# A change to a kernel

A Trainium2 kernel in Tile. Each change is traced through the code before it is run; then its result is given, and at the end why.

## The inputs

From the reference program:

~~~python
D_MODEL = 1024
BATCH = 1
SEQ = 512
DEPTH = 1
HGRN_HEADS = 8
HGRN_DK = 128
HGRN_DV = D_MODEL // HGRN_HEADS
HGRN_KEY_WIDTH = HGRN_HEADS * HGRN_DK
HGRN_WIDTH = HGRN_HEADS * HGRN_DV
HGRN_CHUNK = 64
HYENA_WIDTH = D_MODEL
HYENA_SHORT = 3
HYENA_BANDS = 16
HYENA_EMB = 1 + 2 * HYENA_BANDS
HYENA_FILTER_HIDDEN = 64
HYENA_MIN_DECAY = -math.log(1e-2) / 1.5
HYENA_MAX_DECAY = -math.log(1e-2) / 0.3
PEER_HEADS = 8
PEER_NKEYS = 128
PEER_EXPERTS = PEER_NKEYS * PEER_NKEYS
PEER_QDIM = 256
PEER_TOPK = 16
PEER_TOKEN_BLOCK = 128
N_BRANCHES = 2
IN_SPLITS = (HGRN_KEY_WIDTH, 2 * HGRN_KEY_WIDTH, 3 * HGRN_KEY_WIDTH,
             3 * HGRN_KEY_WIDTH + HGRN_WIDTH, 3 * HGRN_KEY_WIDTH + 2 * HGRN_WIDTH,
             3 * HGRN_KEY_WIDTH + 2 * HGRN_WIDTH + 3 * HYENA_WIDTH)
IN_COLS = 3 * HGRN_KEY_WIDTH + 2 * HGRN_WIDTH + 3 * HYENA_WIDTH + N_BRANCHES * D_MODEL
RMS_EPS = 1e-6
kernel_name = "hgrn2_hyena_peer_hybrid_block"
~~~

The reference program's inputs, by name, type and shape:

~~~text
x: float32 [1, 512, 1024]
norm_mix_g: float32 [1, 1024]
w_in: float32 [1, 1024, 10240]
hgrn_lb_logits: float32 [2, 1024]
hgrn_norm_g: float32 [1, 128]
hyena_conv_w: float32 [1, 3, 3072]
hyena_conv_b: float32 [1, 3072]
filt_w1: float32 [1, 33, 64]
filt_b1: float32 [1, 64]
filt_freq1: float32 [1, 64]
filt_w2: float32 [1, 64, 64]
filt_b2: float32 [1, 64]
filt_freq2: float32 [1, 64]
filt_w3: float32 [1, 64, 2048]
filt_decay: float32 [1, 2048]
hyena_bias: float32 [1, 1024]
w_branch_a: float32 [1, 1024, 1024]
w_branch_b: float32 [1, 1024, 1024]
w_out: float32 [1, 1024, 1024]
norm_ffn_g: float32 [1, 1024]
peer_w_q: float32 [1, 1024, 2048]
peer_subkeys: float32 [1, 8, 2, 128, 128]
peer_u: float32 [1, 16384, 1024]
peer_v: float32 [1, 16384, 1024]
norm_final_g: float32 [1024]
~~~

## The kernel

This version passes the check below.

~~~python
import math
from contextlib import ExitStack
import numpy as np
import concourse.bass as bass
import concourse.tile as tile
from concourse import mybir
F32 = mybir.dt.float32
F32R = mybir.dt.float32r
I32 = mybir.dt.int32
U32 = mybir.dt.uint32
U8 = mybir.dt.uint8
AF = mybir.ActivationFunctionType
ALU = mybir.AluOpType
AX = mybir.AxisListType
PSUM = bass.MemoryType.PSUM
DRAM = bass.MemoryType.DRAM
P = 128
L = 512
D = 1024
KB = D // P
TB = L // P
HEADS = 8
NK = 128
TOPK = 16
EPS = 1e-6
LEVELS = (128, 64, 32, 16, 8, 4, 2)
PAIRS = [(a, b) for a in range(TOPK) for b in range(TOPK) if (a + 1) * (b + 1) <= TOPK]
NPAIR = len(PAIRS)
NEG = -3.0e38
VEC = {}
_o = 0
for _n, _w in (("g_mix", 8), ("lb0", 8), ("lb1", 8), ("hg", 1), ("cw0", 24), ("cw1", 24), ("cw2", 24),
               ("cb", 24), ("hbias", 8), ("f_b1", 1), ("f_q1", 1), ("f_b2", 1), ("f_q2", 1), ("negt", 4),
               ("kscale", 1)):
    VEC[_n] = (_o, _w)
    _o += _w
NVEC = _o
_c2 = (np.array([2 * math.pi - 6.28125], np.float32).view(np.uint32) & np.uint32(0xFFFFF000)).view(np.float32)[0]
TWO_PI = (6.28125, float(_c2), float(2 * math.pi - 6.28125 - float(_c2)))
PI_IN = float(np.float32(3.1415925))
class Ctx:
    pass
def weave(main, fill, per):
    spent = 0.0
    for c in main:
        spent += c or 0.0
        while spent >= per:
            spent -= per
            next(fill, None)
    for _ in fill:
        pass
def mixed(main, fill, n):
    for i, c in enumerate(main):
        yield c
        if i % n == n - 1:
            next(fill, None)
    yield from fill
def run(gen):
    for _ in gen:
        pass
def split(nc, hi, lo, src, eng=None):
    nc.scalar.copy(hi, src)
    return (eng or nc.vector).tensor_sub(lo, src, hi).ins
def mm3(nc, out, terms, stop=True):
    n = len(terms)
    for i, ((ah, al), (bh, bl)) in enumerate(terms):
        nc.tensor.matmul(out, ah, bh, start=(i == 0), stop=False)
        nc.tensor.matmul(out, ah, bl, start=False, stop=False)
        nc.tensor.matmul(out, al, bh, start=False, stop=(stop and i == n - 1))
def vcol(C, name, i=0, n=1):
    o, w = VEC[name]
    return C.vec[:, o + i : o + i + n]
def log_table(C, after=None):
    if after is None:
        return C.nc.scalar.preload_act_table_set("natural_log_exp_and_others").ins
    with C.tc.issue_after(after):
        return C.nc.scalar.preload_act_table_set("natural_log_exp_and_others").ins
def rstd_from(C, out, ms, scale):
    C.nc.scalar.activation(out, ms, AF.Ln, scale=scale, bias=C.eps)
    C.nc.scalar.activation(out, out, AF.Exp, scale=-0.5)
def load_w(C, src, shape, tag="", eng=None):
    nc = C.nc
    raw = C.wraw.tile(shape, F32, name="wraw" + tag)
    nc.sync.dma_start(raw, src)
    hi = C.whi.tile(shape, F32R, name="whi" + tag)
    lo = C.whi.tile(shape, F32R, name="wlo" + tag)
    split(nc, hi, lo, raw, eng)
    return hi, lo
def proj(C, src, xh, xl, eng=None):
    hi, lo = load_w(C, src, [P, KB, P], eng=eng)
    ps = C.ps_mm.tile([P, L], F32, name="ps_mm")
    mm3(C.nc, ps, [((hi[:, k], lo[:, k]), (xh[:, k], xl[:, k])) for k in range(KB)])
    return ps
def block_kernel(tc, a, stop=None):
    nc = tc.nc
    with ExitStack() as ctx:
        const = ctx.enter_context(tc.tile_pool(name="const", bufs=1))
        ident = const.tile([P, P], F32, name="ident")
        ones = const.tile([P, P], F32, name="ones")
        nc.vector.memset(ones, 1.0)
        vec = const.tile([P, NVEC], F32, name="vec")
        nc.scalar.dma_start(vec, a["vec"])
        nc.scalar.dma_start(ident, a["ident"])
        epsc = const.tile([P, 1], F32, name="epsc")
        nc.vector.memset(epsc, EPS)
        C = Ctx()
        C.nc, C.tc, C.a, C.ident, C.ones, C.vec, C.eps, C.stop = nc, tc, a, ident, ones, vec, epsc, stop
        C.outer = ctx
        dp = ctx.enter_context(tc.tile_pool(name="dram", bufs=1, space=DRAM))
        C.Gd = dp.tile([12, P, P * 32], F32, name="Gd")
        C.hd = dp.tile([L, D], F32, name="hd")
        mh, ml = mixer(C)
        with ExitStack() as pctx:
            peer(C, pctx, mh, ml)
def mixer(C):
    nc, tc, a = C.nc, C.tc, C.a
    wctx = C.wctx = ExitStack()
    C.wraw = wctx.enter_context(tc.tile_pool(name="wraw", bufs=3))
    C.whi = wctx.enter_context(tc.tile_pool(name="whi", bufs=2))
    C.ps_mm = wctx.enter_context(tc.tile_pool(name="ps_mm", bufs=3, space=PSUM))
    C.ps_x = wctx.enter_context(tc.tile_pool(name="ps_x", bufs=5, space=PSUM))
    xctx = ExitStack()
    xp = xctx.enter_context(tc.tile_pool(name="xp", bufs=1))
    xh = xp.tile([P, KB, L], F32R, name="xh")
    xl = xp.tile([P, KB, L], F32R, name="xl")
    with tc.tile_pool(name="norm", bufs=1) as np_, tc.tile_pool(name="norm2", bufs=3) as n2:
        xT = np_.tile([P, KB, L], F32, name="xT")
        ss = C.ps_x.tile([P, L], F32, name="ps_x")
        for k in range(KB):
            nc.sync.dma_start(xT[:, k], a["xT"][:, k])
            sq = n2.tile([P, L], F32, name="sq")
            nc.scalar.activation(sq, xT[:, k], AF.Square)
            nc.tensor.matmul(ss, C.ones, sq, start=(k == 0), stop=(k == KB - 1))
        rs = np_.tile([P, L], F32, name="rs")
        rstd_from(C, rs, ss, 1.0 / D)
        for k in range(KB):
            xn = n2.tile([P, L], F32, name="xn")
            nc.vector.scalar_tensor_tensor(xn, xT[:, k], vcol(C, "g_mix", k), rs, op0=ALU.mult, op1=ALU.mult)
            split(nc, xh[:, k], xl[:, k], xn, nc.gpsimd if k % 2 else None)
    rctx = ExitStack()
    branch = rctx.enter_context(tc.tile_pool(name="branch", bufs=1, side="right"))
    C.yb = mg = branch.tile([P, KB, L], F32, name="yb")
    with ExitStack() as c2:
        hyena(C, c2, xh, xl)
    if C.stop == "hyena":
        nc.sync.dma_start(a["dbg"], C.yb)
    with tc.tile_pool(name="gb", bufs=1) as cp, tc.tile_pool(name="gw", bufs=4) as w2:
        yh = cp.tile([P, KB, L], F32R, name="yh")
        yl = cp.tile([P, KB, L], F32R, name="yl")
        gts = []
        for k in range(KB):
            split(nc, yh[:, k], yl[:, k], C.yb[:, k], nc.gpsimd)
        for db in range(KB + 2):
            if db < KB:
                ps = proj(C, a["w_in"][72 + db], xh, xl)
                gt = w2.tile([P, L], F32, name="gt")
                nc.scalar.activation(gt, ps, AF.Sigmoid)
                gts.append(gt)
            if db >= 2:
                ps = proj(C, a["w_b"][db - 2], yh, yl)
                nc.vector.tensor_mul(mg[:, db - 2], ps, gts[db - 2])
    ap = rctx.enter_context(tc.tile_pool(name="branch_a", bufs=1, side="right"))
    ya = ap.tile([P, KB, L], F32, name="ya")
    ga = ap.tile([P, KB, L], F32, name="ga")
    with ExitStack() as c2:
        hgrn(C, c2, xh, xl, ya, ga)
    if C.stop == "hgrn":
        nc.sync.dma_start(a["dbg"], ya)
    xctx.close()
    C.woctx = ExitStack()
    wo = C.wo = C.woctx.enter_context(tc.tile_pool(name="wo", bufs=1))
    mh = wo.tile([P, KB, L], F32R, name="mgh")
    ml = wo.tile([P, KB, L], F32R, name="mgl")
    C.wos = []
    with tc.tile_pool(name="yah", bufs=1) as yp, tc.tile_pool(name="gwa", bufs=2) as w2:
        yh = yp.tile([P, KB, L], F32R, name="yah")
        yl = yp.tile([P, KB, L], F32R, name="yal")
        for k in range(KB):
            split(nc, yh[:, k], yl[:, k], ya[:, k], nc.gpsimd if k % 2 else None)
        nc.scalar.activation(ga, ga, AF.Sigmoid)
        for db in range(KB):
            ps = proj(C, a["w_a"][db], yh, yl)
            t = w2.tile([P, L], F32, name="gt")
            nc.vector.tensor_mul(t, ps, ga[:, db])
            nc.vector.tensor_add(t, t, mg[:, db])
            split(nc, mh[:, db], ml[:, db], t)
            if db >= 2:
                load_wo(C, wo, db - 2)
    rctx.close()
    return mh, ml
def load_wo(C, pool, c):
    nc = C.nc
    if c % 2 == 0:
        C.wos.append((pool.tile([P, KB, 2 * P], F32R, name=f"woh{c}"), pool.tile([P, KB, 2 * P], F32R, name=f"wol{c}")))
    hi, lo = C.wos[c // 2]
    o = (c % 2) * P
    raw = C.wraw.tile([P, KB, P], F32, name="wraw")
    nc.sync.dma_start(raw, C.a["w_o"][c])
    split(nc, hi[:, :, o : o + P], lo[:, :, o : o + P], raw, nc.gpsimd if c % 2 else None)
def reverse(ap):
    step, n = ap.ap[1]
    return bass.AP(ap.tensor, ap.offset + step * (n - 1), [ap.ap[0], [-step, n]])
def hyena(C, ctx, xh, xl):
    nc, tc, a = C.nc, C.tc, C.a
    cp = ctx.enter_context(tc.tile_pool(name="hyc", bufs=1))
    w2 = ctx.enter_context(tc.tile_pool(name="hyw", bufs=2))
    HC = 256
    FH = 64
    NJ = HC // P
    H = L // 2
    def conv(dst, blk):
        ps = proj(C, a["w_in"][40 + blk], xh, xl, nc.gpsimd if blk % 2 else None)
        nc.scalar.activation(dst, ps, AF.Identity, scale=vcol(C, "cw1", blk), bias=vcol(C, "cb", blk))
        nc.vector.scalar_tensor_tensor(dst[:, 1:], ps[:, : L - 1], vcol(C, "cw0", blk), dst[:, 1:], op0=ALU.mult, op1=ALU.add)
        nc.vector.scalar_tensor_tensor(dst[:, : L - 1], ps[:, 1:], vcol(C, "cw2", blk), dst[:, : L - 1], op0=ALU.mult, op1=ALU.add)
    dft = {}
    hid2 = cp.tile([FH, L], F32, name="hid2")
    alt = cp.tile([1, H + 2], F32R, name="alt")
    altc = cp.tile([P, 1], F32R, name="altc")
    def setup(once):
        for name, w in (("ce", H + 2), ("so", H), ("co", H), ("se", H), ("coT", H), ("soT", H + 2)):
            hi = cp.tile([P, 2, w], F32R, name=name + "h")
            lo = cp.tile([P, 2, w], F32R, name=name + "l")
            for t in range(2):
                raw = once.tile([P, L], F32, name="dftraw", tag="ow", bufs=3)[:, :w]
                nc.scalar.dma_start(raw, a[name][:, t])
                split(nc, hi[:, t], lo[:, t], raw)
            dft[name] = (hi, lo)
        raw = once.tile([P, L], F32, name="dftraw", tag="ow", bufs=3)
        nc.scalar.dma_start(raw[:1, : H + 2], a["alt"])
        nc.scalar.dma_start(raw[:, H + 2 : H + 3], a["altc"])
        nc.scalar.copy(alt, raw[:1, : H + 2])
        nc.scalar.copy(altc, raw[:, H + 2 : H + 3])
        zT = w2.tile([P, L], F32, name="zT", tag="x1")[:33]
        nc.scalar.dma_start(zT, a["zT"])
        fw1 = once.tile([33, FH], F32, name="fw1")
        nc.scalar.dma_start(fw1, a["f_w1"])
        fw2 = once.tile([FH, FH], F32, name="fw2")
        nc.scalar.dma_start(fw2, a["f_w2"])
        def sine_layer(dst, ps, b, q):
            arg = once.tile([P, L], F32, name="arg", tag="ow", bufs=3)[:FH]
            kf = once.tile([P, L], F32, name="kf", tag="ow", bufs=3)[:FH]
            nc.vector.tensor_scalar(arg, ps, vcol(C, b)[:FH], vcol(C, q)[:FH], op0=ALU.add, op1=ALU.mult)
            MAGIC = 1.5 * 2.0**23
            nc.vector.tensor_scalar(kf, arg, 1.0 / (2 * math.pi), MAGIC, op0=ALU.mult, op1=ALU.add)
            nc.vector.tensor_scalar(kf, kf, -MAGIC, None, op0=ALU.add)
            for c in TWO_PI:
                nc.vector.scalar_tensor_tensor(arg, kf, -c, arg, op0=ALU.mult, op1=ALU.add)
            nc.vector.tensor_scalar(arg, arg, PI_IN, -PI_IN, op0=ALU.min, op1=ALU.max)
            nc.scalar.activation(dst, arg, AF.Sin)
        hid1 = w2.tile([P, L], F32, name="hid1", tag="vv")[:FH]
        ps = C.ps_x.tile([P, L], F32, name="ps_x")
        nc.tensor.matmul(ps[:FH], fw1, zT, start=True, stop=True)
        sine_layer(hid1, ps[:FH], "f_b1", "f_q1")
        ps = C.ps_x.tile([P, L], F32, name="ps_x")
        nc.tensor.matmul(ps[:FH], fw2, hid1, start=True, stop=True)
        sine_layer(hid2, ps[:FH], "f_b2", "f_q2")
    def ft(dst, mat, fb, src, mid=None):
        mh, ml = dft[mat]
        sl = slice(fb * P, fb * P + P)
        mm3(nc, dst, [((mh[:, t, sl], ml[:, t, sl]), (src[0][:, t], src[1][:, t])) for t in range(2)], stop=mid is None)
        if mid is not None:
            nc.tensor.matmul(dst, alt[:, sl], mid[0], start=False, stop=False)
            nc.tensor.matmul(dst, alt[:, sl], mid[1], start=False, stop=True)
    def nyquist(dst, src, mid):
        for t in range(2):
            nc.tensor.matmul(dst, altc, src[0][:, t], start=(t == 0), stop=False)
            nc.tensor.matmul(dst, altc, src[1][:, t], start=False, stop=False)
        nc.tensor.matmul(dst, alt[:, 0:1], mid[0], start=False, stop=False)
        nc.tensor.matmul(dst, alt[:, 0:1], mid[1], start=False, stop=True)
    def psum(w=HC):
        return C.ps_x.tile([P, L], F32, name="ps_x")[:, :w]
    def hl(pool, shape, name, **kw):
        tag = kw.pop("tag", name)
        return (pool.tile(shape, F32R, name=name + "h", tag=tag + "h", **kw),
                pool.tile(shape, F32R, name=name + "l", tag=tag + "l", **kw))
    for half in range(D // HC):
        x0 = cp.tile([P, NJ, L], F32, name="x0")
        u = cp.tile([P, NJ, L], F32, name="u")
        us = hl(cp, [P, 2, HC], "us")
        ud = hl(cp, [P, 2, HC], "ud")
        um = hl(cp, [1, HC], "um")
        for j in range(NJ):
            cb = half * NJ + j
            x1 = w2.tile([P, L], F32, name="x1")
            vv = w2.tile([P, L], F32, name="vv")
            conv(x1, 8 + cb)
            conv(vv, 16 + cb)
            uj = u[:, j]
            nc.vector.tensor_mul(uj, vv, x1)
            sd = w2.tile([P, 2, H], F32, name="sd")
            rev = reverse(uj[:, H + 1 :])
            nc.scalar.copy(sd[:, :, 0:1], uj[:, None, 0:1].to_broadcast([P, 2, 1]))
            nc.vector.tensor_add(sd[:, 0, 1:], uj[:, 1:H], rev)
            nc.vector.tensor_sub(sd[:, 1, 1:], uj[:, 1:H], rev)
            pt = psum(L)
            for q in range(2):
                for t in range(2):
                    nc.tensor.transpose(pt[:, (2 * q + t) * P : (2 * q + t + 1) * P], sd[:, q, t * P : t * P + P], C.ident)
            js = slice(j * P, j * P + P)
            for q, dst in enumerate((us, ud)):
                split(nc, dst[0][:, :, js], dst[1][:, :, js], pt[:, q * HC : q * HC + HC].rearrange("p (t c) -> p t c", t=2))
            pm = psum(P)
            nc.tensor.matmul(pm[:1], uj[:, H : H + 1], C.ident, start=True, stop=True)
            split(nc, um[0][:, js], um[1][:, js], pm[:1])
            conv(x0[:, j], cb)
        if half == 0:
            with tc.tile_pool(name="hyo", bufs=1, side="right") as once:
                setup(once)
        fw3 = w2.tile([FH, 2, HC], F32, name="fw3", bufs=1)
        nc.scalar.dma_start(fw3, a["f_w3"].rearrange("f (d c) -> f d c", d=2)[:, :, half * HC : half * HC + HC])
        decb = w2.tile([P, 2, HC], F32, name="decb", bufs=1)
        for dr in range(2):
            o = dr * D + half * HC
            nc.scalar.dma_start(decb[:, dr], a["f_decay"][:, o : o + HC].to_broadcast([P, HC]))
        nc.scalar.activation(decb, decb, AF.Abs)
        pm_ = w2.tile([P, 2, 4, HC], F32, name="pm", bufs=1)
        for t in range(TB):
            win = w2.tile([P, 2, HC], F32, name="win")
            nc.scalar.activation(win, decb, AF.Exp, scale=vcol(C, "negt", t))
            ps = psum(2 * HC)
            for dr in range(2):
                nc.tensor.matmul(ps[:, dr * HC : dr * HC + HC], hid2[:, t * P : t * P + P], fw3[:, dr], start=True, stop=True)
            nc.vector.tensor_mul(win, ps.rearrange("p (d c) -> p d c", d=2), win)
            if t == 0:
                nc.vector.memset(win[0:1, 1], 0.0)
            nc.vector.tensor_add(pm_[:, 0, t], win[:, 0], win[:, 1])
            nc.vector.tensor_sub(pm_[:, 1, t], win[:, 0], win[:, 1])
        mid = []
        for q in range(2):
            m = hl(cp, [1, HC], f"fm{q}")
            split(nc, m[0], m[1], pm_[0:1, q, 2])
            mid.append(m)
        nc.vector.memset(pm_[0:1, :, 2], 0.0)
        fold = []
        for q in range(2):
            fh, fl = hl(cp, [P, 4, HC], f"f{q}")
            for o, op in ((0, ALU.add), (2, ALU.subtract)):
                t_ = w2.tile([P, 2, HC], F32, name="fold")
                nc.vector.tensor_tensor(t_, pm_[:, q, 0:2], pm_[:, q, 2:4], op=op)
                split(nc, fh[:, o : o + 2], fl[:, o : o + 2], t_, nc.gpsimd)
                fold.append((fh[:, o : o + 2], fl[:, o : o + 2]))
        ps_, pd_, ms_, md_ = fold
        kA, kB = [], []
        for fb in range(4):
            odd, b = fb // 2, fb % 2
            ps = psum()
            ft(ps, "co" if odd else "ce", b, pd_ if odd else ps_, None if odd else mid[0])
            k_ = cp.tile([P, HC], F32, name=f"kA{fb}")
            if fb == 0:
                nc.scalar.activation(k_, ps, AF.Identity, scale=vcol(C, "kscale"))
            else:
                nc.scalar.mul(k_, ps, 2.0 / 1024)
            kA.append(k_)
            ps = psum()
            ft(ps, "so" if odd else "se", b, ms_ if odd else md_, mid[1] if odd else None)
            k_ = cp.tile([P, HC], F32, name=f"kB{fb}")
            nc.scalar.mul(k_, ps, 2.0 / 1024)
            kB.append(k_)
        kN = w2.tile([1, HC], F32, name="kN", bufs=1)
        ps = psum()
        nyquist(ps[:1], ps_, mid[0])
        nc.scalar.mul(kN, ps[:1], 1.0 / 1024)
        Yr = hl(cp, [P, 4, HC], "Yr", tag="f0")
        Yi = hl(cp, [P, 4, HC], "Yi", tag="f1")
        for fb in range(4):
            odd, b = fb // 2, fb % 2
            ru = psum()
            ft(ru, "co" if odd else "ce", b, ud if odd else us, None if odd else um)
            su = psum()
            ft(su, "so" if odd else "se", b, us if odd else ud, um if odd else None)
            t1 = w2.tile([P, HC], F32, name="t1")
            t2 = w2.tile([P, HC], F32, name="t2")
            nc.vector.tensor_mul(t1, ru, kA[fb])
            nc.vector.tensor_mul(t2, su, kB[fb])
            nc.vector.tensor_sub(t1, t1, t2)
            split(nc, Yr[0][:, fb], Yr[1][:, fb], t1)
            t3 = w2.tile([P, HC], F32, name="t3", tag="t1")
            t4 = w2.tile([P, HC], F32, name="t4", tag="t2")
            nc.vector.tensor_mul(t3, ru, kB[fb])
            nc.vector.tensor_mul(t4, su, kA[fb])
            nc.vector.tensor_add(t3, t3, t4)
            split(nc, Yi[0][:, fb], Yi[1][:, fb], t3)
        un = psum()
        nyquist(un[:1], us, um)
        yn = w2.tile([1, HC], F32, name="yn", bufs=1)
        nc.vector.tensor_mul(yn, un[:1], kN)
        YN = hl(cp, [1, HC], "YN", tag="fm0")
        split(nc, YN[0], YN[1], yn)
        for j in range(NJ):
            cb = half * NJ + j
            cs = slice(j * P, j * P + P)
            pe = psum(H + 2)
            terms = []
            for b in range(2):
                for Y, fb, mat in ((Yr, b, "ce"), (Yi, 2 + b, "soT")):
                    terms.append(((Y[0][:, fb, cs], Y[1][:, fb, cs]), (dft[mat][0][:, b], dft[mat][1][:, b])))
            mm3(nc, pe, terms, stop=False)
            nc.tensor.matmul(pe, YN[0][:, cs], alt, start=False, stop=False)
            nc.tensor.matmul(pe, YN[1][:, cs], alt, start=False, stop=True)
            po = psum(H)
            terms = []
            for b in range(2):
                for Y, fb, mat in ((Yr, 2 + b, "coT"), (Yi, b, "se")):
                    terms.append(((Y[0][:, fb, cs], Y[1][:, fb, cs]), (dft[mat][0][:, b], dft[mat][1][:, b])))
            mm3(nc, po, terms)
            y = w2.tile([P, L], F32, name="yconv")
            ya_ = w2.tile([P, H], F32, name="yodd")
            nc.scalar.copy(ya_, po)
            nc.vector.tensor_add(y[:, :H], pe[:, :H], ya_)
            nc.vector.tensor_sub(reverse(y[:, H + 1 :]), pe[:, 1:H], ya_[:, 1:])
            nc.scalar.copy(y[:, H : H + 1], pe[:, H : H + 1])
            nc.vector.scalar_tensor_tensor(y, u[:, j], vcol(C, "hbias", cb), y, op0=ALU.mult, op1=ALU.add)
            nc.vector.tensor_mul(C.yb[:, cb], y, x0[:, j])
def hgrn(C, ctx, xh, xl, ya, ga):
    nc, tc, a = C.nc, C.tc, C.a
    cp = ctx.enter_context(tc.tile_pool(name="hgc", bufs=1))
    lb = cp.tile([P, HEADS], F32, name="lb")
    omlb = cp.tile([P, HEADS], F32, name="omlb")
    lbs = cp.tile([P, HEADS], F32, name="lbs")
    mx = cp.tile([P, HEADS], F32, name="lbmx")
    e0 = cp.tile([P, 2, HEADS], F32, name="lbe")
    nc.vector.tensor_max(mx, vcol(C, "lb0", 0, 8), vcol(C, "lb1", 0, 8))
    nc.vector.tensor_sub(e0[:, 0], vcol(C, "lb0", 0, 8), mx)
    nc.vector.tensor_sub(e0[:, 1], vcol(C, "lb1", 0, 8), mx)
    nc.scalar.activation(e0, e0, AF.Exp)
    nc.vector.tensor_add(mx, e0[:, 0], e0[:, 1])
    nc.vector.reciprocal(mx, mx)
    nc.vector.tensor_mul(lb, e0[:, 0], mx)
    nc.vector.tensor_scalar(omlb, lb, -1.0, 1.0, op0=ALU.mult, op1=ALU.add)
    nc.vector.tensor_scalar(lbs, lb, 2.0**-60, None, op0=ALU.max)
    masks = cp.tile([P, len(LEVELS), P], U8, name="masks")
    with tc.tile_pool(name="mskf", bufs=1) as mp:
        mf = mp.tile([P, len(LEVELS), P], F32, name="mf")
        nc.scalar.dma_start(mf, a["masks"])
        nc.vector.tensor_copy(masks, mf)
    smask = cp.tile([P, L], F32, name="smask")
    nc.scalar.dma_start(smask, a["smask"])
    w1 = ctx.enter_context(tc.tile_pool(name="hgw1", bufs=1))
    w2 = ctx.enter_context(tc.tile_pool(name="hgw", bufs=2))
    def ap(t, off, dims):
        base = t[:]
        return bass.AP(base.tensor, base.offset + off, [base.ap[0]] + dims)
    st = {}
    def project(hd):
        raw = w2.tile([P, 4, L], F32, name="raw")
        for j, blk in enumerate((8 + hd, 16 + hd, hd, 32 + hd)):
            ps = proj(C, a["w_in"][blk], xh, xl, nc.gpsimd if j % 2 else None)
            nc.scalar.copy(raw[:, j], ps)
            yield
        st[hd] = [raw]
    def values(hd):
        ps = proj(C, a["w_in"][24 + hd], xh, xl, nc.gpsimd)
        vT = w1.tile([P, L], F32, name="vT")
        nc.scalar.copy(vT, ps)
        pt = C.ps_x.tile([P, L], F32, name="ps_x")
        for t in range(TB):
            nc.tensor.transpose(pt[:, t * P : t * P + P], vT[:, t * P : t * P + P], C.ident)
        vh = w2.tile([P, TB, P], F32, name="vh")
        nc.scalar.copy(vh, pt.rearrange("p (t c) -> p t c", t=TB))
        st[hd].insert(1, vh)
    def gates():
        for db in range(KB):
            ps = proj(C, a["w_in"][64 + db], xh, xl, nc.gpsimd if db % 2 else None)
            nc.scalar.copy(ga[:, db], ps)
            yield
    def sigmoids(hd):
        raw = st[hd][0]
        KQ = w2.tile([P, 3, L], F32, name="KQ")
        sg = w1.tile([P, 2, L], F32, name="sg")
        so = w2.tile([P, 2, L], F32, name="so")
        lf = w1.tile([P, 2, L + 1], F32, name="lf")
        nc.scalar.activation(sg, raw[:, 0:2], AF.Sigmoid)
        nc.scalar.activation(KQ[:, 0::2], raw[:, 0:2], AF.Sigmoid, scale=-1.0)
        nc.scalar.activation(so, raw[:, 2:4], AF.Sigmoid)
        nc.vector.memset(lf[:, :, 0:1], 0.0)
        nc.scalar.activation(lf[:, :, 1:], sg, AF.Ln, scale=omlb[:, hd : hd + 1], bias=lbs[:, hd : hd + 1])
        nc.vector.scalar_tensor_tensor(KQ[:, 1], raw[:, 2], omlb[:, hd : hd + 1], so[:, 0], op0=ALU.mult, op1=ALU.mult)
        nc.gpsimd.tensor_mul(so[:, 1], raw[:, 3], so[:, 1])
        st[hd] += [KQ, so, lf]
    def scores(hd):
        raw, vh, KQ, so, lf = st[hd]
        Z = w1.tile([P, 2, L], F32, name="Z")
        nc.vector.tensor_tensor_scan(Z[:, 0], smask, lf[:, 0, 1:], 0.0, op0=ALU.mult, op1=ALU.add)
        nc.vector.tensor_tensor_scan(Z[:, 1], lf[:, 1, :L], smask, 0.0, op0=ALU.add, op1=ALU.mult)
        sct = w2.tile([P, 4, P], F32, name="sct")
        ksum = w1.tile([P, L], F32, name="ksum")
        nc.gpsimd.tensor_add(ksum, KQ[:, 0], KQ[:, 2])
        pd = C.ps_x.tile([P, L], F32, name="ps_x")
        for c in range(4):
            cs = slice(c * P, c * P + P)
            nc.tensor.matmul(pd[:, cs], ksum[:, cs], KQ[:, 1, cs], start=True, stop=True)
        nc.scalar.copy(sct, pd.rearrange("p (c t) -> p c t", c=4))
        yield 2.0
        for li, m in enumerate(LEVELS):
            hm, nb = m // 2, L // m
            Dt = w2.tile([P, 2, L], F32, name="Dt")
            KM = w2.tile([P, 2, L], F32, name="KM")
            h5 = lambda t: t.rearrange("p d (n s i) -> p d n s i", s=2, i=hm)
            ref = ap(Z, hm - 1, [[L + 1, 2], [m, nb], [0, hm]])
            z5, d5, k5 = h5(Z), h5(Dt), h5(KM)
            q5 = KQ.rearrange("p d (n s i) -> p d n s i", s=2, i=hm)
            nc.vector.tensor_tensor(d5[:, :, :, 0], ref, z5[:, :, :, 0], op=ALU.subtract)
            nc.vector.tensor_tensor(d5[:, :, :, 1], z5[:, :, :, 1], ref, op=ALU.subtract)
            nc.scalar.activation(Dt, Dt, AF.Exp)
            nc.vector.tensor_mul(k5[:, :, :, 0], q5[:, 0:2, :, 0], d5[:, :, :, 0])
            nc.vector.tensor_mul(k5[:, 1, :, 1], q5[:, 1, :, 1], d5[:, 0, :, 1])
            nc.vector.tensor_mul(k5[:, 0, :, 1], q5[:, 2, :, 1], d5[:, 1, :, 1])
            pl = C.ps_x.tile([P, L], F32, name="ps_x")
            for c in range(4):
                cs = slice(c * P, c * P + P)
                nc.tensor.matmul(pl[:, cs], KM[:, 0, cs], KM[:, 1, cs], start=True, stop=True)
            nc.vector.copy_predicated(sct, masks[:, li : li + 1, :].to_broadcast([P, 4, P]),
                                      pl.rearrange("p (c t) -> p c t", c=4))
            yield 3.1
        tot = w1.tile([P, 2, 4], F32, name="tot")
        nc.vector.tensor_copy(tot[:, 0], Z[:, 0, P - 1 :: P])
        nc.vector.tensor_add(tot[:, 1], Z[:, 1, P - 1 :: P], lf[:, 1, P::P])
        edec = w1.tile([P, 2, 4], F32, name="edec")
        nc.scalar.activation(edec, tot, AF.Exp)
        EZ = w1.tile([P, 2, L], F32, name="EZ")
        E0 = w1.tile([P, 2, L], F32, name="E0")
        nc.vector.tensor_tensor(EZ.rearrange("p d (c i) -> p d c i", i=P), tot[:, :, :, None].to_broadcast([P, 2, 4, P]),
                                Z.rearrange("p d (c i) -> p d c i", i=P), op=ALU.subtract)
        nc.scalar.activation(EZ, EZ, AF.Exp)
        nc.scalar.activation(E0, Z, AF.Exp)
        nc.vector.tensor_mul(EZ, KQ[:, 0:2], EZ)
        nc.vector.tensor_mul(E0, KQ[:, 1:3], E0)
        yield 3.5
        S = w1.tile([P, 2, 3, P], F32, name="S")
        for dr in range(2):
            src = EZ[:, 0] if dr == 0 else E0[:, 1]
            pt = C.ps_x.tile([P, L], F32, name="ps_x")
            for j in range(3):
                c = j + dr
                nc.tensor.transpose(pt[:, j * P : j * P + P], src[:, c * P : c * P + P], C.ident)
            KT = w1.tile([P, 3, P], F32, name=f"KT{dr}")
            nc.scalar.copy(KT, pt[:, : 3 * P].rearrange("p (j k) -> p j k", j=3))
            pst = C.ps_x.tile([P, L], F32, name="ps_x")
            for j in range(3):
                c = j + dr
                nc.tensor.matmul(pst[:, j * P : j * P + P], KT[:, j], vh[:, c], start=True, stop=True)
            p3 = pst.rearrange("p (j k) -> p j k", k=P)
            order = (0, 1, 2) if dr == 0 else (2, 1, 0)
            prev = None
            for j in order:
                c = j + dr
                if prev is None:
                    nc.vector.tensor_copy(S[:, dr, j], p3[:, j])
                else:
                    nc.vector.scalar_tensor_tensor(S[:, dr, j], S[:, dr, prev], edec[:, dr, c : c + 1], p3[:, j],
                                                   op0=ALU.mult, op1=ALU.add)
                prev = j
            yield 0.7
        st[hd] += [sct, S, EZ, E0]
    def outputs(hd):
        raw, vh, KQ, so, lf, sct, S, EZ, E0 = st[hd]
        po = C.ps_x.tile([P, L], F32, name="ps_x")
        for c in range(4):
            cs = slice(c * P, c * P + P)
            nc.tensor.matmul(po[:, cs], vh[:, c], sct[:, c], start=True, stop=False)
            if c > 0:
                nc.tensor.matmul(po[:, cs], S[:, 0, c - 1], E0[:, 0, cs], start=False, stop=(c == 3))
            if c < 3:
                nc.tensor.matmul(po[:, cs], S[:, 1, c], EZ[:, 1, cs], start=False, stop=True)
        o2 = w1.tile([P, L], F32, name="o2")
        nc.scalar.activation(o2, po, AF.Square)
        pm = C.ps_x.tile([P, L], F32, name="ps_x")
        nc.tensor.matmul(pm, C.ones, o2, start=True, stop=True)
        rs = w1.tile([P, L], F32, name="hrs")
        rstd_from(C, rs, pm, 1.0 / P)
        nc.vector.tensor_mul(rs, po, rs)
        nc.vector.scalar_tensor_tensor(ya[:, hd], rs, vcol(C, "hg"), so[:, 1], op0=ALU.mult, op1=ALU.mult)
    run(project(0))
    sigmoids(0)
    values(0)
    for hd in range(HEADS):
        last = hd == HEADS - 1
        weave(scores(hd), gates() if last else project(hd + 1), 3.5 if last else 6.0)
        if not last:
            sigmoids(hd + 1)
            values(hd + 1)
        outputs(hd)
def token_rstd(C, pool, src, name):
    nc = C.nc
    junk = pool.tile([P, D], F32, name="junk", bufs=1)
    ms = pool.tile([P, 1], F32, name=name)
    nc.scalar.activation(junk, src, AF.Square, accum_out=ms)
    rstd_from(C, ms, ms, 1.0 / D)
    return ms
GTB = 0
DTB = (1, 2, 3)
ND = len(DTB) * P
T0 = DTB[0] * P
RING = 30
GQ = 32
NG = ND // GQ
GR = 8
def peer(C, ctx, mh, ml):
    nc, tc, a = C.nc, C.tc, C.a
    cp = ctx.enter_context(tc.tile_pool(name="prc", bufs=1, side="right"))
    xh = cp.tile([P, KB, L], F32R, name="pxh")
    xl = cp.tile([P, KB, L], F32R, name="pxl")
    xg = cp.tile([P, D], F32, name="xg")
    gate = cp.tile([P, TB, P], F32, name="gate")
    eid = cp.tile([P, TB, P], F32, name="eid")
    v16 = cp.tile([P, TB, 16, TOPK], F32, name="v16")
    i16 = cp.tile([P, TB, 16, TOPK], U32, name="i16")
    pio = cp.tile([P, NPAIR], F32, name="pio")
    nc.gpsimd.iota(pio, pattern=[[1, NPAIR]], base=0, channel_multiplier=0, allow_small_or_imprecise_dtypes=True)
    iota = cp.tile([P, P], F32, name="iota")
    nc.gpsimd.iota(iota, pattern=[[1, P]], base=0, channel_multiplier=0, allow_small_or_imprecise_dtypes=True)
    gidx = cp.tile([P, P], I32, name="gidx")
    gdot = cp.tile([P, P], F32, name="gdot")
    gw = cp.tile([P, P], F32, name="gw")
    queries(C, mh, ml, xh, xl, xg, v16, i16)
    C.wctx.close()
    if C.stop == "mixer":
        return
    rowctx = ExitStack()
    pu = rowctx.enter_context(tc.tile_pool(name="pu", bufs=2))
    ring = rowctx.enter_context(tc.tile_pool(name="ring", bufs=RING + 2))
    ps_a = ctx.enter_context(tc.tile_pool(name="ps_a", bufs=2, space=PSUM))
    acts = {}
    anchor = [None]
    def act_row(r):
        raw = pu.tile([P, KB, P], F32, name="uraw", bufs=3)
        nc.sync.dma_start(raw, a["uT"][r])
        uh = pu.tile([P, KB, P], F32R, name="uh")
        ul = pu.tile([P, KB, P], F32R, name="ul")
        anchor[0] = split(nc, uh, ul, raw, nc.gpsimd)
        pa = ps_a.tile([P, 512], F32, name="ps_a")
        mm3(nc, pa[:, :ND], [((uh[:, k], ul[:, k]), (xh[:, k, T0 : T0 + ND], xl[:, k, T0 : T0 + ND])) for k in range(KB)])
        g = ring.tile([P, ND], F32, name="gact")
        nc.scalar.activation(g, pa[:, :ND], AF.Gelu_apprx_tanh)
        acts[r] = g
    def act_rows(n):
        for r in range(n):
            act_row(r)
            yield
    with tc.tile_pool(name="slw", bufs=2) as sw, tc.tile_pool(name="gb", bufs=1) as gb, \
            tc.tile_pool(name="go", bufs=3) as go, tc.tile_pool(name="ps_g", bufs=3, space=PSUM) as ps_g:
        def main():
            yield from select(C, sw, DTB[0], v16, i16, gate, eid, pio)
            for k, tb in enumerate(DTB):
                nxt = select(C, sw, (DTB + (GTB,))[k + 1], v16, i16, gate, eid, pio)
                yield from mixed(gates_out(C, gb, go, ps_g, k, tb, gate, eid, iota), nxt, 3)
        weave(main(), act_rows(RING), 3.8)
        if C.stop == "select":
            nc.sync.dma_start(a["dbg2"][:, 0], gate)
            nc.sync.dma_start(a["dbg2"][:, 1], eid)
    pv = rowctx.enter_context(tc.tile_pool(name="pv", bufs=2))
    gp = rowctx.enter_context(tc.tile_pool(name="gp", bufs=3))
    ps_o = ctx.enter_context(tc.tile_pool(name="ps_o", bufs=1, space=PSUM))
    acc = [ps_o.tile([P, 2, 512], F32, name=f"acc{t}") for t in range(len(DTB))]
    gacc = xg
    def gather(tab, j):
        t = gp.tile([P, D], F32, name="grow")
        with tc.issue_after(anchor[0]):
            nc.gpsimd.indirect_dma_start(out=t, out_offset=None, in_=tab,
                                         in_offset=bass.IndirectOffsetOnAxis(ap=gidx[:, j : j + 1], axis=0))
        return t
    def gathered():
        nc.vector.tensor_copy(gidx, eid[:, GTB])
        for j in range(P):
            t = gather(a["u"], j)
            nc.vector.scalar_tensor_tensor(t, t, 1.0, xg, op0=ALU.mult, op1=ALU.mult, accum_out=gdot[:, j : j + 1])
            yield 1.2
        nc.scalar.activation(gw, gdot, AF.Gelu_apprx_tanh)
        nc.vector.tensor_mul(gw, gw, gate[:, GTB])
        for j in range(P):
            t = gather(a["v"], j)
            if j == 0:
                nc.vector.tensor_scalar(gacc, t, gw[:, 0:1], None, op0=ALU.mult)
            else:
                nc.vector.scalar_tensor_tensor(gacc, t, gw[:, j : j + 1], gacc, op0=ALU.mult, op1=ALU.add)
            yield 1.2
    prep = {}
    def prepare(r):
        raw = pv.tile([P, D], F32, name="vraw")
        nc.sync.dma_start(raw, a["v"][r * P : r * P + P])
        vh = pv.tile([P, D], F32R, name="vh")
        vl = pv.tile([P, D], F32R, name="vl")
        late = r + RING >= NK
        ins = split(nc, vh, vl, raw, nc.gpsimd if late else None)
        if late:
            anchor[0] = ins
        if r % GR == 0:
            gt = pv.tile([P, NG, GR * GQ], F32, name="gt")
            nc.sync.dma_start(gt, C.Gd[:, :, r * GQ : (r + GR) * GQ].rearrange("g p x -> p g x"))
            prep["gt"] = gt
        o = (r % GR) * GQ
        g = acts.pop(r)
        g3 = g.rearrange("p (g t) -> p g t", t=GQ)
        nc.vector.tensor_mul(g3, g3, prep["gt"][:, :, o : o + GQ])
        gh = pv.tile([P, ND], F32R, name="gh")
        gl = pv.tile([P, ND], F32R, name="gl")
        split(nc, gh, gl, g)
        prep[r] = vh, vl, gh, gl
    def combine(r, ks=range(len(DTB))):
        vh, vl, gh, gl = prep[r]
        for k in ks:
            ts_ = slice(k * P, k * P + P)
            for c in range(2):
                ds_ = slice(c * 512, c * 512 + 512)
                nc.tensor.matmul(acc[k][:, c], gh[:, ts_], vh[:, ds_], start=(r == 0), stop=False)
                nc.tensor.matmul(acc[k][:, c], gh[:, ts_], vl[:, ds_], start=False, stop=False)
                nc.tensor.matmul(acc[k][:, c], gl[:, ts_], vh[:, ds_], start=False, stop=(r == NK - 1))
    def rows():
        prepare(0)
        for r in range(NK):
            if r + RING < NK:
                act_row(r + RING)
            if r + 1 < NK:
                prepare(r + 1)
            if r < NK - 2:
                combine(r)
            elif r == NK - 1:
                for k in range(len(DTB)):
                    for q in (NK - 2, NK - 1):
                        combine(q, (k,))
            yield 7.6 if r + RING < NK else 3.8
    weave(rows(), gathered(), 3.15)
    rowctx.close()
    with tc.tile_pool(name="fin", bufs=1) as fp, tc.tile_pool(name="fin2", bufs=2) as f2:
        gf = fp.tile([P, D], F32, name="gf")
        nc.scalar.dma_start(gf, a["g_fin"].to_broadcast([P, D]))
        for tb in (GTB,) + DTB:
            ht = f2.tile([P, D], F32, name="ht")
            nc.scalar.dma_start(ht, C.hd[tb * P : tb * P + P])
            nc.vector.tensor_add(ht, ht, gacc if tb == GTB else acc[DTB.index(tb)].rearrange("p c d -> p (c d)"))
            rs = token_rstd(C, f2, ht, "frs")
            nc.vector.scalar_tensor_tensor(ht, ht, rs, gf, op0=ALU.mult, op1=ALU.mult)
            nc.sync.dma_start(a["out"][tb * P : tb * P + P], ht)
def queries(C, mh, ml, xh, xl, xg, v16, i16):
    nc, tc, a = C.nc, C.tc, C.a
    with tc.tile_pool(name="wo4", bufs=1) as w4, tc.tile_pool(name="wo2", bufs=2) as wo2:
        load_wo(C, w4, 6)
        load_wo(C, w4, 7)
        gfn = w4.tile([P, D], F32, name="gfn")
        nc.scalar.dma_start(gfn, a["g_ffn"].to_broadcast([P, D]))
        for tb in range(TB):
            h = wo2.tile([P, D], F32, name="h")
            nc.scalar.dma_start(h, a["x"][tb * P : tb * P + P])
            ts_ = slice(tb * P, tb * P + P)
            for c, (hi, lo) in enumerate(C.wos):
                ps = C.ps_mm.tile([P, L], F32, name="ps_mm")
                mm3(nc, ps[:, :256], [((mh[:, k, ts_], ml[:, k, ts_]), (hi[:, k], lo[:, k])) for k in range(KB)])
                nc.vector.tensor_add(h[:, c * 256 : c * 256 + 256], ps[:, :256], h[:, c * 256 : c * 256 + 256])
            nc.scalar.dma_start(C.hd[ts_], h)
            if C.stop == "mixer":
                nc.scalar.dma_start(a["out"][ts_], h)
            rs = token_rstd(C, wo2, h, "prs")
            xn = xg if tb == GTB else h
            nc.vector.scalar_tensor_tensor(xn, h, rs, gfn, op0=ALU.mult, op1=ALU.mult)
            for half in range(2):
                pt = C.ps_x.tile([P, 512], F32, name="ps_x")
                for j in range(4):
                    k = half * 4 + j
                    nc.tensor.transpose(pt[:, j * P : j * P + P], xn[:, k * P : k * P + P], C.ident)
                ks = slice(half * 4, half * 4 + 4)
                split(nc, xh[:, ks, ts_], xl[:, ks, ts_], pt.rearrange("p (j t) -> p j t", j=4))
    C.woctx.close()
    with tc.tile_pool(name="slc", bufs=1) as cp, tc.tile_pool(name="slw0", bufs=2) as w2:
        sk = cp.tile([P, 16, P], F32, name="sk")
        nc.scalar.dma_start(sk, a["skT"])
        def scores(hp, ps):
            qT = w2.tile([P, L], F32, name="qT")
            nc.scalar.copy(qT, ps)
            pt = C.ps_x.tile([P, 512], F32, name="ps_x")
            for tb in range(TB):
                nc.tensor.matmul(pt[:, tb * P : tb * P + P], qT[:, tb * P : tb * P + P], sk[:, hp], start=True, stop=True)
            s = w2.tile([P, TB, P], F32, name="s")
            nc.scalar.copy(s, pt.rearrange("p (t n) -> p t n", t=TB))
            for tb in range(TB):
                top16(C, w2, v16[:, tb, hp], i16[:, tb, hp], s[:, tb])
        first = []
        for hp in range(2):
            hi, lo = load_w(C, a["w_q"][hp], [P, KB, P])
            first.append((hi, lo, C.ps_mm.tile([P, L], F32, name="ps_mm")))
        for half in range(2):
            for hp in range(2):
                hi, lo, ps = first[hp]
                ts_ = slice(half * 256, half * 256 + 256)
                mm3(nc, ps[:, ts_], [((hi[:, k], lo[:, k]), (xh[:, k, ts_], xl[:, k, ts_])) for k in range(KB)])
        for hp in range(16):
            scores(hp, first[hp][2] if hp < 2 else proj(C, a["w_q"][hp], xh, xl, nc.gpsimd if hp % 2 else None))
def pair_groups():
    out, o, aa = [], 0, 0
    while aa < TOPK:
        nb = TOPK // (aa + 1)
        ae = aa
        while ae < TOPK and TOPK // (ae + 1) == nb:
            ae += 1
        out.append((aa, ae - aa, nb, o))
        o += (ae - aa) * nb
        aa = ae
    return out
def select(C, w2, tb, v16, i16, gate, eid, pio):
    nc = C.nc
    i16f = w2.tile([P, 16, TOPK], F32, name="i16f")
    nc.vector.tensor_copy(i16f, i16[:, tb])
    ctop = w2.tile([P, HEADS, TOPK], F32, name="ctop")
    cpos = w2.tile([P, HEADS, TOPK], U32, name="cpos")
    cs = w2.tile([P, HEADS, NPAIR], F32, name="cs")
    ci = w2.tile([P, HEADS, NPAIR], F32, name="ci")
    i1x = w2.tile([P, HEADS, TOPK], F32, name="i1x")
    vv = v16[:, tb].rearrange("p (h q) k -> p h q k", q=2)
    ii = i16f.rearrange("p (h q) k -> p h q k", q=2)
    nc.vector.tensor_scalar(i1x, ii[:, :, 0], 128.0, None, op0=ALU.mult)
    for a0, na, nb, off in pair_groups():
        for dst, x1, x2 in ((cs, vv[:, :, 0], vv[:, :, 1]), (ci, i1x, ii[:, :, 1])):
            nc.vector.tensor_tensor(
                dst[:, :, off : off + na * nb].rearrange("p h (a b) -> p h a b", b=nb),
                x1[:, :, a0 : a0 + na, None].to_broadcast([P, HEADS, na, nb]),
                x2[:, :, None, :nb].to_broadcast([P, HEADS, na, nb]), op=ALU.add)
    yield 2.5
    for hd in range(HEADS):
        top16(C, w2, ctop[:, hd], cpos[:, hd], cs[:, hd])
    yield 5.0
    ex = w2.tile([P, HEADS, TOPK], F32, name="ex")
    sm = w2.tile([P, HEADS], F32, name="sm")
    mx = w2.tile([P, HEADS], F32, name="mx")
    nc.vector.tensor_reduce(mx, ctop, axis=AX.X, op=ALU.max)
    nc.vector.tensor_tensor(ex, ctop, mx[:, :, None].to_broadcast([P, HEADS, TOPK]), op=ALU.subtract)
    nc.scalar.activation(ex, ex, AF.Exp)
    nc.vector.reduce_sum(sm, ex, axis=AX.X)
    nc.vector.reciprocal(sm, sm)
    nc.vector.tensor_tensor(gate[:, tb].rearrange("p (h k) -> p h k", h=HEADS), ex,
                            sm[:, :, None].to_broadcast([P, HEADS, TOPK]), op=ALU.mult)
    cpf = w2.tile([P, HEADS, TOPK], F32, name="cpf")
    nc.vector.tensor_copy(cpf, cpos)
    yield 1.5
    shape = [P, TOPK, NPAIR]
    for hd in range(HEADS):
        one = w2.tile(shape, F32, name="one")
        nc.vector.tensor_tensor(one, pio[:, None, :].to_broadcast(shape), cpf[:, hd, :, None].to_broadcast(shape),
                                op=ALU.is_equal)
        nc.gpsimd.tensor_mul(one, one, ci[:, hd, None, :].to_broadcast(shape))
        nc.vector.reduce_sum(eid[:, tb, hd * TOPK : hd * TOPK + TOPK], one, axis=AX.X)
        yield 1.8
def gates_out(C, gb, go, ps_g, k, tb, gate, eid, iota):
    nc = C.nc
    i1 = gb.tile([P, P], F32, name="i1")
    i2 = gb.tile([P, P], F32, name="i2")
    ii = gb.tile([P, P], I32, name="ii")
    nc.vector.tensor_copy(ii, eid[:, tb])
    nc.vector.tensor_scalar(ii, ii, 127, None, op0=ALU.bitwise_and)
    nc.vector.tensor_copy(i2, ii)
    nc.vector.tensor_sub(i1, eid[:, tb], i2)
    nc.vector.tensor_scalar(i1, i1, 1.0 / 128, None, op0=ALU.mult)
    tr = gb.tile([P, 3, P], F32, name="tr")
    pt = ps_g.tile([P, 512], F32, name="ps_g")
    for j, src in enumerate((i1, i2, gate[:, tb])):
        nc.tensor.transpose(pt[:, j * P : j * P + P], src, C.ident)
    nc.vector.tensor_copy(tr, pt[:, : 3 * P].rearrange("p (j t) -> p j t", j=3))
    NB = P // 4
    made, prods = {}, {}
    for b in range(NB + 2):
        if b < NB:
            t = b * 4
            one = go.tile([P, 2, 4, P], F32, name="one", bufs=3)
            nc.vector.tensor_tensor(one, iota[:, None, None, :].to_broadcast([P, 2, 4, P]),
                                    tr[:, 0:2, t : t + 4, None].to_broadcast([P, 2, 4, P]), op=ALU.is_equal)
            o2 = go.tile([P, 4, P], F32, name="o2", bufs=3)
            for q in range(4):
                nc.scalar.activation(o2[:, q], one[:, 1, q], AF.Copy, scale=tr[:, 2, t + q : t + q + 1])
            made[b] = one, o2
        if 0 < b <= NB:
            one, o2 = made.pop(b - 1)
            pg = prods[b - 1] = ps_g.tile([P, 512], F32, name="ps_g")
            for q in range(4):
                nc.tensor.matmul(pg[:, q * P : q * P + P], o2[:, q], one[:, 0, q], start=True, stop=True)
        if b > 1:
            g, t0 = divmod((b - 2) * 4, GQ)
            if t0 == 0:
                Gs = gb.tile([P, P, GQ], F32, name="Gs", bufs=2)
            nc.scalar.copy(Gs[:, :, t0 : t0 + 4].rearrange("p i t -> p t i"), prods.pop(b - 2).rearrange("p (t i) -> p t i", t=4))
            if t0 + 4 == GQ:
                nc.sync.dma_start(C.Gd[k * (P // GQ) + g], Gs.rearrange("p i t -> p (i t)"))
        yield 1.65
def top16(C, pool, val, idx, src):
    nc = C.nc
    rest = pool.tile(list(src.shape), F32, name="rest", tag=f"rest{src.shape[-1]}")
    nc.vector.max(val[:, 0:8], src)
    nc.vector.max_index(idx[:, 0:8], val[:, 0:8], src)
    nc.vector.match_replace(rest, val[:, 0:8], src, NEG)
    nc.vector.max(val[:, 8:16], rest)
    nc.vector.max_index(idx[:, 8:16], val[:, 8:16], rest)
def constants():
    H = L // 2
    n = np.arange(H)
    def trig(f, k, t):
        return f(2 * np.pi * ((k[None, :] * t[:, None]) % (2 * L)) / (2 * L))
    blk = lambda m: np.ascontiguousarray(m.reshape(2, P, -1).transpose(1, 0, 2), np.float32)
    sign = ((-1.0) ** n)[:, None]
    zero = np.zeros((H, 1))
    c = {"ce": blk(np.concatenate([trig(np.cos, 2 * n, n), sign, zero], 1)), "se": blk(trig(np.sin, 2 * n, n)),
         "co": blk(trig(np.cos, 2 * n + 1, n)), "so": blk(trig(np.sin, 2 * n + 1, n)),
         "coT": blk(trig(np.cos, 2 * n + 1, n).T),
         "soT": blk(np.concatenate([trig(np.sin, 2 * n + 1, n).T, sign, zero], 1)),
         "alt": np.concatenate([sign[:, 0], [1.0, 0.0]])[None].astype(np.float32),
         "altc": sign[:P].astype(np.float32), "ident": np.eye(P, dtype=np.float32)}
    s = np.arange(P)[:, None]
    t = np.arange(P)[None, :]
    masks = np.stack([((s // m) == (t // m)) & ((s % m < m // 2) != (t % m < m // 2)) for m in LEVELS], 1)
    c["masks"] = masks.astype(np.float32)
    sm = np.ones((P, L), np.float32)
    sm[:, ::P] = 0
    c["smask"] = sm
    pos = np.arange(L, dtype=np.float32)
    tt = (pos / np.float32(L - 1)).astype(np.float32)
    bands = np.linspace(1e-4, 15, 16, dtype=np.float32)
    an = (np.float32(2.0 * math.pi / L) * pos[:, None]) * bands[None, :]
    z = np.concatenate([tt[:, None], np.cos(an), -np.sin(an)], -1).astype(np.float32)
    order = np.concatenate([np.arange(H + 1), np.arange(L - 1, H, -1)])
    c["zT"] = np.ascontiguousarray(z[order].T)
    c["_negt"] = np.ascontiguousarray(-tt[order].reshape(TB, P).T)
    ks = np.full((P, 1), 2.0 / 1024, np.float32)
    ks[0] = 1.0 / 1024
    c["_kscale"] = ks
    return c
def layout(inputs):
    A = {k: np.asarray(v) for k, v in inputs.items()}
    c = constants()
    out = {k: v for k, v in c.items() if k[0] != "_"}
    ca = np.ascontiguousarray
    x = A["x"][0]
    out["x"] = ca(x)
    out["xT"] = ca(x.T.reshape(KB, P, L).transpose(1, 0, 2))
    cols = lambda w, width: ca(w.reshape(KB, P, -1, width).transpose(2, 1, 0, 3))
    w = A["w_in"][0]
    out["w_in"] = cols(w, P)
    out["w_v"] = cols(w[:, 3072:4096], 256)
    out["w_a"] = cols(A["w_branch_a"][0], P)
    out["w_b"] = cols(A["w_branch_b"][0], P)
    out["w_o"] = cols(A["w_out"][0], P)
    out["w_q"] = cols(A["peer_w_q"][0], P)
    out["skT"] = ca(A["peer_subkeys"][0].reshape(16, NK, P).transpose(2, 0, 1))
    out["uT"] = ca(A["peer_u"][0].reshape(NK, NK, KB, P).transpose(0, 3, 2, 1))
    out["u"] = ca(A["peer_u"][0])
    out["v"] = ca(A["peer_v"][0])
    out["f_w1"] = ca(A["filt_w1"][0])
    out["f_w2"] = ca(A["filt_w2"][0])
    out["f_w3"] = ca(A["filt_w3"][0])
    out["f_decay"] = ca(A["filt_decay"])
    out["g_ffn"] = ca(A["norm_ffn_g"])
    out["g_fin"] = ca(A["norm_final_g"][None, :])
    vec = np.zeros((P, NVEC), np.float32)
    def put(name, v):
        o, wd = VEC[name]
        v = v.reshape(-1)
        if v.shape[0] == 64:
            vec[:64, o] = v
        else:
            vec[:, o : o + wd] = v.reshape(wd, P).T
    put("g_mix", A["norm_mix_g"][0])
    put("lb0", A["hgrn_lb_logits"][0])
    put("lb1", A["hgrn_lb_logits"][1])
    put("hg", A["hgrn_norm_g"][0])
    for j in range(3):
        put(f"cw{j}", A["hyena_conv_w"][0, j])
    put("cb", A["hyena_conv_b"][0])
    put("hbias", A["hyena_bias"][0])
    put("f_b1", A["filt_b1"][0])
    put("f_q1", A["filt_freq1"][0])
    put("f_b2", A["filt_b2"][0])
    put("f_q2", A["filt_freq2"][0])
    o, wd = VEC["negt"]
    vec[:, o : o + wd] = c["_negt"]
    o, wd = VEC["kscale"]
    vec[:, o : o + wd] = c["_kscale"]
    out["vec"] = vec
    return out
def kernel(**inputs):
    import concourse.bacc as bacc
    from concourse.bass_utils import run_bass_kernel_spmd
    arrays = layout(inputs)
    nc = bacc.Bacc("TRN2", target_bir_lowering=False, num_devices=1)
    args = {k: nc.dram_tensor("in_" + k, v.shape, mybir.dt.from_np(v.dtype), kind="ExternalInput").ap()
            for k, v in arrays.items()}
    args["out"] = nc.dram_tensor("out", (L, D), F32, kind="ExternalOutput").ap()
    with tile.TileContext(nc) as tc:
        block_kernel(tc, args)
    r = run_bass_kernel_spmd(nc, [{"in_" + k: v for k, v in arrays.items()}], core_ids=[0])
    return np.asarray(r.results[0]["out"]).reshape(1, L, D)
~~~

## The check

Each version is built for the chip and then run in the instruction-level simulator with its race detector on. The run must end, and the outputs must be finite and agree with the reference within bounds. A version can fail by a data race, a semaphore race, a deadlock, NaN or inf, wrong values, a read of memory that it has not written, or a refusal by the build. The simulator fills memory that was never written with NaN and refuses most reads of bytes that still belong to an earlier tile. Tile gives a tile its slot at its first write; tiles of one tag take their slots in the order in which the code first writes them, while other ready work may be reordered; a deadlock over slots is found when the kernel is built. The race detector takes semaphore waits and drains, with what follows from them, as order. Queue order serves between TensorE's matmuls and transposes, except in the row-tile case below; on another engine it does not order a compute instruction's write after an earlier compute instruction's read, whatever the distance. It also counts as data races, when nothing orders them, two engines on one PSUM bank and 32-partition quadrant, reads included; two matmuls from different row tiles of one tiling mode into one bank and quadrant; and two Pool instructions in which different Q7 cores both read or both write the same 16 partitions, the cores being counted from each operand's start partition. A wait on an engine's compute instruction covers its earlier compute instructions. Most reads of SBUF or PSUM bytes last written under another tensor's name are refused, padding included.

## Change 1, to the kernel above

~~~diff
--- before.py
+++ after.py
@@ -593,6 +593,7 @@
 ND = len(DTB) * P
 T0 = DTB[0] * P
 RING = 30
+ON_V = 1
 GQ = 32
 NG = ND // GQ
 GR = 8
@@ -645,7 +646,7 @@
             for k, tb in enumerate(DTB):
                 nxt = select(C, sw, (DTB + (GTB,))[k + 1], v16, i16, gate, eid, pio)
                 yield from mixed(gates_out(C, gb, go, ps_g, k, tb, gate, eid, iota), nxt, 3)
-        weave(main(), act_rows(RING), 3.8)
+        weave(main(), act_rows(RING), 3.85)
         if C.stop == "select":
             nc.sync.dma_start(a["dbg2"][:, 0], gate)
             nc.sync.dma_start(a["dbg2"][:, 1], eid)
@@ -849,28 +850,33 @@
     nc.vector.tensor_copy(i2, ii)
     nc.vector.tensor_sub(i1, eid[:, tb], i2)
     nc.vector.tensor_scalar(i1, i1, 1.0 / 128, None, op0=ALU.mult)
-    tr = gb.tile([P, 3, P], F32, name="tr")
+    tr = gb.tile([P, P // 4, 8], F32, name="tr")
+    tg = gb.tile([P, P], F32, name="tg")
     pt = ps_g.tile([P, 512], F32, name="ps_g")
     for j, src in enumerate((i1, i2, gate[:, tb])):
         nc.tensor.transpose(pt[:, j * P : j * P + P], src, C.ident)
-    nc.vector.tensor_copy(tr, pt[:, : 3 * P].rearrange("p (j t) -> p j t", j=3))
+    nc.vector.tensor_copy(tr.rearrange("p b (j t) -> p j b t", j=2), pt[:, : 2 * P].rearrange("p (j b t) -> p j b t", j=2, t=4))
+    nc.vector.tensor_copy(tg, pt[:, 2 * P : 3 * P])
     NB = P // 4
     made, prods = {}, {}
     for b in range(NB + 2):
         if b < NB:
             t = b * 4
-            one = go.tile([P, 2, 4, P], F32, name="one", bufs=3)
-            nc.vector.tensor_tensor(one, iota[:, None, None, :].to_broadcast([P, 2, 4, P]),
-                                    tr[:, 0:2, t : t + 4, None].to_broadcast([P, 2, 4, P]), op=ALU.is_equal)
+            one = go.tile([P, 8, P], F32, name="one", bufs=3)
             o2 = go.tile([P, 4, P], F32, name="o2", bufs=3)
+            nc.vector.tensor_tensor(one[:, :8 - ON_V], iota[:, None, :].to_broadcast([P, 8 - ON_V, P]),
+                                    tr[:, b, : 8 - ON_V, None].to_broadcast([P, 8 - ON_V, P]), op=ALU.is_equal)
             for q in range(4):
-                nc.scalar.activation(o2[:, q], one[:, 1, q], AF.Copy, scale=tr[:, 2, t + q : t + q + 1])
+                if q < 4 - ON_V:
+                    nc.scalar.activation(o2[:, q], one[:, 4 + q], AF.Copy, scale=tg[:, t + q : t + q + 1])
+                else:
+                    nc.vector.tensor_scalar(o2[:, q], iota, tr[:, b, 4 + q : 5 + q], tg[:, t + q : t + q + 1], op0=ALU.is_equal, op1=ALU.mult)
             made[b] = one, o2
         if 0 < b <= NB:
             one, o2 = made.pop(b - 1)
             pg = prods[b - 1] = ps_g.tile([P, 512], F32, name="ps_g")
             for q in range(4):
-                nc.tensor.matmul(pg[:, q * P : q * P + P], o2[:, q], one[:, 0, q], start=True, stop=True)
+                nc.tensor.matmul(pg[:, q * P : q * P + P], o2[:, q], one[:, q], start=True, stop=True)
         if b > 1:
             g, t0 = divmod((b - 2) * 4, GQ)
             if t0 == 0:
@@ -878,7 +884,7 @@
             nc.scalar.copy(Gs[:, :, t0 : t0 + 4].rearrange("p i t -> p t i"), prods.pop(b - 2).rearrange("p (t i) -> p t i", t=4))
             if t0 + 4 == GQ:
                 nc.sync.dma_start(C.Gd[k * (P // GQ) + g], Gs.rearrange("p i t -> p (i t)"))
-        yield 1.65
+        yield 0.4
 def top16(C, pool, val, idx, src):
     nc = C.nc
     rest = pool.tile(list(src.shape), F32, name="rest", tag=f"rest{src.shape[-1]}")
~~~

### Trace

1. The diff, hunk by hunk.
 - `ON_V = 1` is a new module constant.
 - The first weave's budget goes from 3.8 to 3.85.
 - `tr` becomes [P, 32, 8], and a new `tg` [P, P] joins it in pool `gb` (bufs=1). The single PSUM evacuation of `pt` becomes two VectorE copies.
 - `one` becomes [P, 8, P] under the same tag and bufs=3. Its compare writes 7 of the 8 rows.
 - `o2` gets rows 0..2 from ScalarE and row 3 from a VectorE `tensor_scalar`.
 - The matmul's moving operand becomes `one[:, q]`.
 - `yield 1.65` becomes `yield 0.4`.

2. Bytes per partition. The old `tr` was 3*128*4 = 1536. The new `tr` is 32*8*4 = 1024 and `tg` is 512, again 1536. `one` was 2*4*128*4 = 4096 and is now 8*128*4 = 4096. `o2` is unchanged at 2048, and no PSUM tile is added. Space does not grow.

3. The split evacuation. The destination `tr.rearrange("p b (j t) -> p j b t", j=2)` has shape [P, 2, 32, 4] with element steps 4, 8, 1. The source `pt[:, : 2 * P].rearrange("p (j b t) -> p j b t", j=2, t=4)` gives b = 256/(2*4) = 32, so [P, 2, 32, 4] with steps 128, 4, 1. The shapes agree. Each operand has three free dims, as `d5[:, :, :, 0]` already has in `hgrn`. There is one PSUM input, and the Trainium skill's PSUM page allows VectorE one tensor input from there. The result is `tr[p, b, 4*j + t] = pt[p, j*128 + 4*b + t]`: entries 0..3 hold i1 for tokens 4b..4b+3 and entries 4..7 hold i2. At b = 31, j = 1, t = 3 the source column is 128+124+3 = 255, the last one taken. All 256 elements of `tr` are written. `tg` takes columns 256..383, which the third transpose (the gate) wrote; columns 384..511 stay unread as before.

4. The compare. `iota[:, None, :].to_broadcast([P, 7, P])` meets `tr[:, b, : 7, None].to_broadcast([P, 7, P])`. The integer index removes b, so the second shape is [P, 7, 1] before broadcasting; `cpf[:, hd, :, None]` is the same form. Rows 0..3 of `one` become one-hots of i1 for the four tokens, and rows 4..6 one-hots of i2 for tokens 0..2.

5. Is row 7 of `one` ever read? It has no writer, so a read would meet NaN or another tile's bytes. ScalarE reads `one[:, 4 + q]` only under `q < 4 - ON_V`, so q = 0..2 and rows 4..6. The matmul reads `one[:, q]` for q = 0..3, so rows 0..3. No access reaches row 7, and the whole tile is never used as an operand.

6. The new VectorE instruction for q = 3: `tensor_scalar(o2[:, 3], iota, tr[:, b, 7:8], tg[:, t + 3 : t + 4], op0=ALU.is_equal, op1=ALU.mult)`. Both scalars are [P, 1] and fp32, so the shared-dtype rule is met. All operands start at partition 0 in SBUF, which also rules out the mixed-quadrant hang. The value is (iota == i2 of token 4b+3) times that token's gate, what `AF.Copy` with `scale` made from the old row. The compare yields 0 or 1, and indices up to 127 are exact in fp32. At b = 31, t + 4 = 128, the end of `tg`.

7. The matmul: `o2[:, q]` as stationary [P, P], `one[:, q]` as moving [P, P]. It formerly used `one[:, 0, q]`, the i1 one-hot of token q, and row q is the same thing. The output is again [i2, i1] for the token, so the `Gs` layout and the `Gd` store stay valid.

8. Does having two engines write `o2` open a race? ScalarE covers rows 0..2 and VectorE row 3, disjoint bytes. Matmul q depends on its own row's writer, and Tile emits those waits from access history. When the slot is reused, both writers must follow the PE reads of the old tile; the release depends on all accessors, and two-engine tiles such as `sd` (a `scalar.copy`, then VectorE adds) rest on the same tracking. The bytes belong to SBUF, so no bank conflict arises. `tr` and `tg` are reused at the next k; their previous readers (VectorE, ScalarE) are recorded accesses too.

9. Can the slots deadlock? `one` and `o2` for b = 3 need the tiles of b = 0, last read by the matmuls issued in trip b = 1. For b = 31 they need those of b = 28, read in trip 29. `ps_g` has 3 slots: `pg` for block 3 (trip 4) needs the slot of block 0, copied out in trip 2; `pt` is drained before the loop. `Gs` with bufs=2 is unaffected. Every release precedes its request in code order. The VectorE write may become the first write of an `o2`, but that only moves the slot grant and waits for the same earlier matmuls.

10. The weave. Within `mixed`, the 34 trips of `gates_out` call `next(fill)` 11 times, at i = 2, 5, ..., 32. `select` has 3 + 8 = 11 yields, so its cost is not counted there and the trailing `yield from` only finishes it. Main's cost is now 23.4 (first select) + 3*34*0.4 = 40.8, together 64.2, which at 3.85 gives 16 rows. Before, 23.4 + 168.3 = 191.7 at 3.8 would have covered all 30. Are 14 rows lost? `for _ in fill: pass` in `weave` runs the remainder, so `acts` holds 0..29 before `rows()` begins.

11. Do the late rows upset pools? They are issued still inside the `with` block. `ring` has 32 slots for 30 activations, and `uraw`, `uh`, `ul`, `ps_a` rotate in row order without depending on `gates_out`. PSUM at that time is 2 + 3 banks; afterwards `ps_o` takes 6 beside `ps_a`'s 2, as before. At the end of this weave `anchor[0]` still stands at row 29's GpSimd split.

12. Weighing: the data mapping, scalar operands, lifetimes and weave remainder all hold. The riskiest new access is the partly written `one`, closed by `if q < 4 - ON_V`, with the shared `o2` next, closed by tracked dependencies. No failure was found; the forecast is that the version passes, with some residual doubt over builder checks on the new access patterns.

Verdict before the run: it passes the check (chance of passing: 92 in 100).

### Result

The version passed the check.

## Why change 1 passed

A near version was refused by the build:

~~~text
AssertionError: matmul output free dimension mismatch: expected 1 (rhs free dimension), but got 128
  line 45, in weave: for c in main:
  line 648, in main: yield from mixed(gates_out(C, gb, go, ps_g, k, tb, gate, eid, iota), nxt, 3)
  line 53, in mixed: for i, c in enumerate(main):
  line 879, in gates_out: nc.tensor.matmul(pg[:, q * P : q * P + P], o2[:, q], one[:, 0, q], start=True, stop=True)
~~~

From that version to this one:

~~~diff
--- before.py
+++ after.py
@@ -877,5 +877,5 @@
             pg = prods[b - 1] = ps_g.tile([P, 512], F32, name="ps_g")
             for q in range(4):
-                nc.tensor.matmul(pg[:, q * P : q * P + P], o2[:, q], one[:, 0, q], start=True, stop=True)
+                nc.tensor.matmul(pg[:, q * P : q * P + P], o2[:, q], one[:, q], start=True, stop=True)
         if b > 1:
             g, t0 = divmod((b - 2) * 4, GQ)
~~~

The change flattens `one` from [P, 2, 4, P] to [P, 8, P], so every reader must be re-indexed. The reader most easily missed is the matmul's moving operand. It now reads `one[:, q]`, a [P, 128] row holding token q's i1 one-hot, because `tr.rearrange("p b (j t) -> p j b t", j=2)` puts i1 in entries 0..3. Its 128 columns match the 128 columns of the output slice `pg[:, q * P : q * P + P]`, while the stationary `o2[:, q]`, also [P, 128], gives the output its 128 partitions.

The near version kept `one[:, 0, q]`. On the three-dimensional tile that picks one element per partition, column q of row 0. The build said so: "expected 1 (rhs free dimension), but got 128". For a plain matmul like this one, the output's free width must equal that of the moving operand; this rule comes from the message. The printed difference between the two versions is that one index.

The layout has a second exposure: row 7 is never written, since the compare fills `one[:, :8 - ON_V]`. Its readers stop short of it. ScalarE takes `one[:, 4 + q]` only under `if q < 4 - ON_V`, so rows 4..6, and the matmul takes rows 0..3. The fourth `o2` row is built from `iota` and two [P, 1] scalars instead.

The trace in hindsight. The forecast was right. 

Step 7 decided it: it matched row q of the new `one` with the old `one[:, 0, q]` and kept both operands [P, P]. Step 5 closed the unwritten row 7, and step 3 the regrouping of `tr`, whose last source column is 128 + 124 + 3 = 255.

The pass settles, for the build and the simulator, the doubt left in step 12 about builder checks on the new access patterns, and the shared writing of `o2` in step 8. Step 8 rests on Tile's tracking of accesses rather than on printed waits. Behaviour on a chip: not run.

To carry over. When a tile's dimensions are flattened, re-derive the shape and meaning of every indexed read, matmul operands included. If a compare then fills only some rows, check that no read reaches the unfilled one.
